# A change to a kernel

A Trainium2 kernel in raw Bass. Each change is traced through the code before it is run; then its result is given, and at the end why.

## The inputs

From the reference program:

~~~python
D_MODEL = 1024
BATCH = 1
SEQ = 256
DEPTH = 2
EXPAND = 2
D_INNER = EXPAND * D_MODEL
POOL_WINDOWS = (2, 4, 8, 16)
N_POOL_GROUPS = len(POOL_WINDOWS)
POOL_GROUP_DIM = D_INNER // N_POOL_GROUPS
HEAD_DIM = 128
N_HEADS = D_INNER // HEAD_DIM
MOBA_BLOCK = 256
MOBA_TOPK = 3
Q_CHUNK = 16
ROPE_THETA = 10000.0
EPS = 1e-6
N_MIXERS = 2
kernel_name = "hybrid_pool_moba_gated"
_drawn_inputs = setup_inputs
def setup_inputs(seed: int = 0) -> dict:
    key = jax.random.key(seed)
    ks = jax.random.split(key, 12)
    f32 = jnp.float32
    nrm = jax.random.normal
    x = nrm(ks[0], (BATCH, SEQ, D_MODEL), f32)
    norm0 = 1.0 + 0.02 * nrm(ks[1], (D_MODEL,), f32)
    w_in0 = nrm(ks[2], (D_MODEL, 2 * D_INNER), f32) * D_MODEL ** -0.5
    w_pool0 = nrm(ks[3], (N_POOL_GROUPS, POOL_GROUP_DIM, POOL_GROUP_DIM), f32) * POOL_GROUP_DIM ** -0.5
    pool_scale0 = 1.0 + 0.02 * nrm(ks[4], (D_INNER,), f32)
    w_out0 = nrm(ks[5], (D_INNER, D_MODEL), f32) * D_INNER ** -0.5
    norm1 = 1.0 + 0.02 * nrm(ks[6], (D_MODEL,), f32)
    w_in1 = nrm(ks[7], (D_MODEL, 4 * D_INNER), f32) * D_MODEL ** -0.5
    q_norm1 = 1.0 + 0.02 * nrm(ks[8], (HEAD_DIM,), f32)
    k_norm1 = 1.0 + 0.02 * nrm(ks[9], (HEAD_DIM,), f32)
    w_out1 = nrm(ks[10], (D_INNER, D_MODEL), f32) * D_INNER ** -0.5
    return {"x": x,
            "norm0": norm0, "w_in0": w_in0, "w_pool0": w_pool0,
            "pool_scale0": pool_scale0, "w_out0": w_out0,
            "norm1": norm1, "w_in1": w_in1, "q_norm1": q_norm1,
            "k_norm1": k_norm1, "w_out1": w_out1}
def setup_inputs(seed=0):
    import zlib
    import numpy as np
    out = dict(_drawn_inputs(seed))
    spreads = {}
    factors = {'norm0': 3.919, 'pool_scale0': 6.169, 'norm1': 8.0, 'q_norm1': 8.0, 'k_norm1': 8.0}
    for name, (base, spread) in spreads.items():
        noise = np.random.default_rng([zlib.crc32(name.encode()), seed]).standard_normal(out[name].shape)
        drawn = base * np.exp(spread * noise) if base else spread * noise
        out[name] = __import__('jax').numpy.asarray(drawn.astype(out[name].dtype))
    for name, factor in factors.items():
        out[name] = (out[name] * factor).astype(out[name].dtype)
    return out
~~~

## The kernel

This version passes the check below. Parts that the changes do not touch are left out, as marked.

~~~python
from contextlib import ExitStack
import numpy as np
import concourse.bass as bass
from concourse import mybir
F32 = mybir.dt.float32
F32R = mybir.dt.float32r
ALU = mybir.AluOpType
ACT = mybir.ActivationFunctionType
AX_X = mybir.AxisListType.X
P = 128
Q = 32
MOVED = 16 * (P // Q)
SEQ = 256
D_MODEL = 1024
D_INNER = 2048
HEAD_DIM = 128
POOL_WINDOWS = (2, 4, 8, 16)
ROPE_THETA = 10000.0
EPS = 1e-6
TT = SEQ // P
KD = D_MODEL // P
KI = D_INNER // P
COLS = 512
GK = 4
GROUPS = D_INNER // COLS
HPG = COLS // HEAD_DIM
RING = 4
EDGE = max(POOL_WINDOWS)
PADDED = EDGE + SEQ
WARM_UP = 15
MASKED = -1e30
NO_MAX = -3.4e38
N_POOL = 4 * GROUPS
# ... lines 34 to 36 left out
N_END = N_OUT1 + 8
OUT1_ORDER = [(0, 0), (0, 1), (1, 0), (1, 1), (0, 2), (1, 2), (0, 3), (1, 3)]
C_COS = 0
C_SIN = C_COS + TT * HEAD_DIM
C_END = C_SIN + TT * HEAD_DIM
def constant_tables():
    edge = np.stack([w / np.minimum(np.arange(EDGE) + 1, w) for w in POOL_WINDOWS]).astype(np.float32)
    edge = np.ascontiguousarray(np.broadcast_to(edge.reshape(1, -1), (P, GROUPS * EDGE)))
    inv = np.float32(ROPE_THETA) ** (-np.arange(0, HEAD_DIM, 2, dtype=np.float32) / np.float32(HEAD_DIM))
    ang = np.arange(SEQ, dtype=np.float32)[:, None] * inv[None, :].astype(np.float32)
    cos, sin = np.cos(ang), np.sin(ang)
    cos2 = np.concatenate([cos, cos], 1).reshape(TT, P, HEAD_DIM).transpose(1, 0, 2)
    sin2 = np.concatenate([-sin, sin], 1).reshape(TT, P, HEAD_DIM).transpose(1, 0, 2)
    table = np.concatenate([cos2.reshape(P, -1), sin2.reshape(P, -1)], 1).astype(np.float32)
    assert table.shape[1] == C_END
    return table, edge
class Chain:
    def __init__(self, eng, sem):
        self.eng, self.sem, self.base, self.made = eng, sem, 0, 0
    def mark(self, ins):
        ins.then_inc(self.sem, 1)
        self.made += 1
        return self.base + self.made
    def wait(self, value):
        self.eng.wait_ge(self.sem, value)
    def done(self, ins):
        self.wait(self.mark(ins))
    def rebase(self, base):
        self.base, self.made = base, 0
def bass_hybrid_trunk(nc, x, w_in0, w_pool0, w_out0, w_in1, w_out1, xT_in, gains_in, qk_gains, table, edge_table,
                      out):
    with ExitStack() as ctx:
        def sb(name, shape, dt=F32):
            return ctx.enter_context(nc.sbuf_tensor(name, shape, dt))
        def sem(name):
            return ctx.enter_context(nc.semaphore(name))
# ... lines 73 to 75 left out
        xs = sb("xs", [P, TT, D_MODEL])
        hT_hi = sb("hT_hi", [P, KD, SEQ], F32R)
        hT_lo = sb("hT_lo", [P, KD, SEQ], F32R)
        aT_hi = sb("aT_hi", [P, KI, SEQ], F32R)
        aT_lo = sb("aT_lo", [P, KI, SEQ], F32R)
        wide = sb("wide", [P, TT, D_INNER])
        uT = sb("uT", [P, HPG, PADDED])
        edges = sb("edges", [P, GROUPS, EDGE])
        rstd_b = sb("rstd_b", [P, SEQ])
        diag = sb("diag", [P, TT, P])
        square_ones = sb("square_ones", [P, P])
        ysb = sb("ysb", [P, 2, TT, COLS])
        k_s = sb("k_s", [P, TT, COLS])
        qkT = sb("qkT", [P, 2, HPG, SEQ])
        probs = sb("probs", [P, 3 * P])
        probsT = sb("probsT", [P, 3 * P])
# ... lines 92 to 97 left out
        ones = sb("ones", [P, 1])
        rstd = sb("rstd", [P, TT])
        rstd_half = sb("rstd_half", [P, TT])
        minus_half = sb("minus_half", [P, 8])
        qk_mean = sb("qk_mean", [P, 2, TT, HPG])
        qk_sum = sb("qk_sum", [P, 2, TT, HPG])
        q_rstd = sb("q_rstd", [P, 2, TT, HPG])
        k_rstd = sb("k_rstd", [P, TT, HPG])
        row_max = sb("row_max", [P, HPG, TT])
        exp_bias = sb("exp_bias", [P, HPG, TT])
        minus_rstd = sb("minus_rstd", [P, 2, TT, HPG])
        row_sum = sb("row_sum", [P, HPG, TT])
        row_inv = sb("row_inv", [P, HPG, TT])
        o_scale = sb("o_scale", [P, HPG, TT])
        qT = qkT[:, 0]
        kT = qkT[:, 1].rearrange("p h s -> p (h s)").rearrange("p (a t h i) -> p t h a i", a=P // Q, t=TT, h=HPG)
        y1_blocks = uT[:, :, :].rearrange("p f s -> p (f s)")[:, 0:TT * COLS]
        sums = [buf.rearrange("p a b n -> p (a b n)")[:, 0:HPG * PADDED].rearrange("p (f s) -> p f s", f=HPG)
                for buf in (ysb[:, :, :, :], qkT[:, :, :, :])]
        pooled = k_s[:, :, :].rearrange("p t n -> p (t n)").rearrange("p (f s) -> p f s", f=HPG)
        zeros = k_s[:, 1, COLS - P:]
        xT = wide[:, :, :].rearrange("p t n -> p (t n)")[:, 2 * D_MODEL:].rearrange("p (k s) -> p k s", k=KD)
        sqT = ysb[:, :, :, :].rearrange("p b t n -> p (b t n)")
        quarters = wide[:, :, :].rearrange("p t n -> p (t n)").rearrange("p (c t n) -> p c t n", c=4, t=TT)
        gate1 = quarters[:, 0]
        scratch = [quarters[:, 1], quarters[:, 2]]
        qk = [quarters[:, 3], k_s[:, :, :]]
        y1 = ysb[:, 0]
        y1T = y1_blocks.rearrange("p (a t h i) -> p a t h i", a=P // Q, t=TT, h=HPG)
        v_s = ysb[:, 1]
        staged = wide[:, :, :].rearrange("p t n -> p (t n)")
        gain_q = staged[:, C_END:C_END + HEAD_DIM]
        gain_k = staged[:, C_END + HEAD_DIM:C_END + 2 * HEAD_DIM]
        acc = [[ctx.enter_context(nc.psum_tensor(f"acc{b}{t}", [P, COLS], F32)) for t in range(TT)] for b in range(2)]
        aux = [ctx.enter_context(nc.psum_tensor(f"aux{i}", [P, COLS], F32)) for i in range(4)]
# ... lines 133 to 149 left out
        sqT_made, sqT_summed = sem("sqT_made"), sem("sqT_summed")
        sumT_made, mean_made = sem("sumT_made"), sem("mean_made")
        sumsq_made, rstd_made = sem("sumsq_made"), sem("rstd_made")
        h_turned, h_hi, h_split = sem("h_turned"), sem("h_hi"), sem("h_split")
        pooled_hi, pooled_split = sem("pooled_hi"), sem("pooled_split")
        tanh_made, gate_made = sem("tanh_made"), sem("gate_made")
        y0_made = sem("y0_made")
        y_turned, y_hi, y_split = sem("y_turned"), sem("y_hi"), sem("y_split")
        x1_made = sem("x1_made")
        qkv_out = [sem("q_out"), sem("k_out"), sem("v_out")]
        summed = [sem("q_summed"), sem("k_summed")]
        squared = [sem("q_squared"), sem("k_squared")]
        qk_scaled = sem("qk_scaled")
        k_rstd_made, k_scaled = sem("k_rstd_made"), sem("k_scaled")
        qk_blocked = [sem("q_blocked"), sem("k_blocked")]
        qT_made = sem("qT_made")
        qkT_landed = [sem("qT_landed"), sem("kT_landed")]
        y1_blocked, y1T_landed = sem("y1_blocked"), sem("y1T_landed")
        qk_stored, y1_stored = [sem("q_stored"), sem("k_stored")], sem("y1_stored")
        scores_ready, bias_made, exp_made = sem("scores_ready"), sem("bias_made"), sem("exp_made")
        p_turned, pT_made, o_ready, y1_made = sem("p_turned"), sem("pT_made"), sem("o_ready"), sem("y1_made")
        out_made, out_stored = sem("out_made"), sem("out_stored")
        dve_chain, pool_chain = sem("dve_chain"), sem("pool_chain")
        between = [nc.dram_tensor(f"between{i}", (P, TT * COLS), F32, kind="Internal").ap() for i in range(3)]
        block = ctx.enter_context(nc.Block())
        def y_tiles(dst, g, t):
            return dst[:, HPG * g:HPG * (g + 1), t * P:(t + 1) * P].rearrange("p h (a i) -> p h a i", i=Q)
        def product_ready(eng, t, i, n):
            if t == 0:
                eng.wait_ge(tile0_ready, i + 1)
            else:
                eng.wait_ge(w_used, n + 1)
        w_in0_v = w_in0.rearrange("(k p) n -> p k n", p=P)
        w_out0_v = w_out0.rearrange("(k p) n -> p k n", p=P)
        w_in1_v = w_in1.rearrange("(k p) n -> p k n", p=P)
        w_out1_v = w_out1.rearrange("(k p) n -> p k n", p=P)
        @block.sync
        def _(sp):
            def load(slot, src, n=None):
                if n is not None:
                    sp.wait_ge(w_split, n - RING + 1)
                sp.dma_start(raw[:, slot, :].rearrange("p (k n) -> p k n", k=GK), src).then_inc(raw_landed[slot], 16)
            def load_in0(j, g, n=None):
                src = w_in0_v[:, (j % 2) * GK:(j % 2 + 1) * GK, bass.ds((j // 2) * D_INNER + g * COLS, COLS)]
                load(j, src, n)
            for i in range(2 * GK):
                n, k = i // GK, i % GK
                sp.dma_start(raw[:, n, k * COLS:(k + 1) * COLS],
                             w_in0_v[:, i, 0:COLS]).then_inc((*piece_landed[n], raw_landed[n])[k], 16)
            load_in0(2, 0)
            load_in0(3, 0)
            sp.dma_start(edges[:, :, :].rearrange("p g n -> p (g n)"), edge_table).then_inc(edges_landed, 16)
            sp.dma_start(staged[:, 0:C_END], table).then_inc(table_landed, 16)
            sp.dma_start(staged[:, C_END:C_END + 2 * HEAD_DIM],
                         qk_gains.partition_broadcast(P)).then_inc(table_landed, 16)
            for g in range(1, GROUPS):
                for j in range(4):
                    load_in0(j, g, 4 * g + j)
            sp.dma_start(xs[:, :, :], x[0].rearrange("(t p) n -> p t n", p=P)).then_inc(x_landed, 16)
            for g in range(GROUPS):
                load(g, w_pool0[g].rearrange("(k p) n -> p k n", p=P), N_POOL + g)
            for h in range(2):
                for q in range(4):
                    load(q, w_out0_v[:, q * GK:(q + 1) * GK, h * COLS:(h + 1) * COLS], N_OUT0 + 4 * h + q)
            def move_blocks(dst, blocks, between, times, stored, landed):
                if times:
                    sp.wait_ge(landed, MOVED * times)
                sp.dma_start(between, blocks).then_inc(stored, 16)
                sp.wait_ge(stored, 16 * (times + 1))
                quadrants = between.rearrange("(a j) (b n) -> b j a n", j=Q, n=2 * P)
                for b in range(P // Q):
                    sp.dma_start(dst[b * Q:(b + 1) * Q, :].rearrange("j (a n) -> j a n", n=2 * P),
                                 quadrants[b]).then_inc(landed, 16)
            def flat(buf):
                return buf.rearrange("p t n -> p (t n)")
            def move_q(g):
                sp.wait_ge(qk_blocked[0], g + 1)
                move_blocks(flat(scratch[0]), flat(scratch[0]), between[0], g, qk_stored[0], qkT_landed[0])
            def move_k(g):
                sp.wait_ge(qk_blocked[1], g + 1)
                sp.wait_ge(scores_ready, HPG * g)
                move_blocks(flat(qkT[:, 1]), flat(scratch[1]), between[1], g, qk_stored[1], qkT_landed[1])
            def move_y1(g):
                sp.wait_ge(y1_blocked, g + 1)
                move_blocks(y1_blocks, y1_blocks, between[2], g, y1_stored, y1T_landed)
            for i in range(8 * GROUPS + 8):
                g, j = divmod(i - 7, 8)
                if i >= 7 and g < GROUPS:
                    if j == 3:
                        move_q(g)
                    if j == 5:
                        move_k(g)
                    if j == 7 and g > 0:
                        move_y1(g - 1)
                if i < 8 * GROUPS:
                    g, j = divmod(i, 8)
                    src = w_in1_v[:, (j % 2) * GK:(j % 2 + 1) * GK, bass.ds((j // 2) * D_INNER + g * COLS, COLS)]
                    load(j % RING, src, N_L1 + 8 * g + j)
                else:
                    h, q = OUT1_ORDER[i - 8 * GROUPS]
                    load(i % RING, w_out1_v[:, q * GK:(q + 1) * GK, h * COLS:(h + 1) * COLS], N_L1 + i)
            for i in range(2 * TT):
                h, t = i // TT, i % TT
                sp.wait_ge(out_made, i + 1)
                sp.dma_start(out[0, t * P:(t + 1) * P, h * COLS:(h + 1) * COLS],
                             ysb[:, h, t, :]).then_inc(out_stored, 16)
            sp.wait_ge(out_stored, 16 * 2 * TT)
        @block.gpsimd
        def _(pool):
            chain = Chain(pool, pool_chain)
            chain.done(pool.memset(ident[:, :], 0.0))
            pool.affine_select(out=ident[:, :], in_=ident[:, :], compare_op=ALU.not_equal, fill=1.0, base=0,
                               pattern=[[-1, P]], channel_multiplier=1).then_inc(ident_made, 1)
            chain.done(pool.memset(minus_half[:, :], -0.5))
            pool.memset(ones[:, :], 1.0)
            pool.memset(square_ones[:, :], 1.0)
            def row_norm():
                chain.done(pool.tensor_scalar(mean[:, :], mean[:, :], 1.0, EPS, ALU.mult, ALU.add))
                chain.done(pool.tensor_tensor(rstd[:, :], mean[:, :], minus_half[:, 0:TT], ALU.pow))
                pool.tensor_scalar(rstd_half[:, :], rstd[:, :], 0.5, 1.0, ALU.mult, ALU.mult).then_inc(rstd_made, 1)
            pool.wait_ge(raw_landed[2], 16)
            pool.tensor_scalar(w_hi[:, 2, 0:2 * COLS], raw[:, 2, 0:2 * COLS], 1.0, 1.0, ALU.mult,
                               ALU.mult).then_inc(half_hi[0], 1)
            pool.wait_ge(mean_made, 1)
            row_norm()
            chain.done(pool.memset(mask[:, :], 0.0))
            chain.done(pool.affine_select(out=mask[:, P:], in_=mask[:, P:], compare_op=ALU.is_ge, fill=MASKED,
                                          base=0, pattern=[[-1, P]], channel_multiplier=1))
            pool.wait_ge(table_landed, 2 * 16)
            half = HEAD_DIM // 2
            chain.done(pool.tensor_scalar(gain_k, gain_k, HEAD_DIM ** 0.5, 1.0, ALU.mult, ALU.mult))
            for i, gain in enumerate((gain_q, gain_k)):
                for t in range(TT):
                    cos = staged[:, C_COS + t * HEAD_DIM:C_COS + (t + 1) * HEAD_DIM]
                    sin = staged[:, C_SIN + t * HEAD_DIM:C_SIN + (t + 1) * HEAD_DIM]
                    pool.tensor_tensor(rope_tab[:, 2 * i, t, :], cos, gain, ALU.mult)
                    pool.tensor_tensor(rope_tab[:, 2 * i + 1, t, 0:half], sin[:, 0:half], gain[:, half:], ALU.mult)
                    last = pool.tensor_tensor(rope_tab[:, 2 * i + 1, t, half:], sin[:, half:], gain[:, 0:half],
                                              ALU.mult)
            last.then_inc(tables_made, 1)
            pool.wait_ge(sumsq_made, 2 * TT)
            chain.done(pool.tensor_tensor(mean[:, :], sumsq[:, :, 0], sumsq[:, :, 1], ALU.add))
            chain.done(pool.tensor_scalar(mean[:, :], mean[:, :], 1.0 / D_MODEL, 1.0, ALU.mult, ALU.mult))
            row_norm()
            def norms(g, i):
                pool.wait_ge(squared[i], g + 1)
                if i == 0 and g >= 2:
                    pool.wait_ge(exp_made, HPG * (g - 1))
                ins = pool.tensor_tensor(q_rstd[:, g % 2] if i == 0 else k_rstd[:, :, :], qk_mean[:, i],
                                         minus_half[:, :].rearrange("p (t h) -> p t h", t=TT), ALU.pow)
                if i == 0:
                    chain.done(ins)
                    pool.tensor_scalar(minus_rstd[:, g % 2], q_rstd[:, g % 2], -1.0, 1.0, ALU.mult,
                                       ALU.mult).then_inc(qk_scaled, 1)
                else:
                    ins.then_inc(k_rstd_made, 1)
            for g in range(GROUPS):
                norms(g, 0)
                norms(g, 1)
        @block.scalar
        def _(act):
            act.dma_start(gains[:, :], gains_in).then_inc(gains_landed, 16)
            for b in range(KD // 2):
                act.dma_start(xT[:, 2 * b:2 * b + 2, :], xT_in[:, 2 * b:2 * b + 2, :]).then_inc(xT_landed[b], 16)
            act.wait_ge(pool_chain, 2)
            act.activation(row_sum[:, 0, 0:1], minus_half[:, 0:1], ACT.Exp)
            def weight_hi(n, slot, landed):
                act.wait_ge(raw_landed[slot], landed)
                act.wait_ge(w_used, n - RING + 1)
                act.activation(w_hi[:, slot, :], raw[:, slot, :], ACT.Copy).then_inc(hi_made, 1)
            def static_hi(n):
                weight_hi(n, n % RING, 16 * (n // RING + 1))
            def turned_hi(dst, f0, bank, turned, made, gain=None):
                act.wait_ge(turned[0], turned[1])
                if gain is None:
                    act.activation(dst[:, bass.ds(f0, 2), :].rearrange("p f s -> p (f s)"), aux[bank][:, :],
                                   ACT.Copy).then_inc(made, 1)
                    return
                for j in range(2):
                    ins = act.activation(dst[:, f0 + j, :], aux[bank][:, j * SEQ:(j + 1) * SEQ], ACT.Copy,
                                         scale=gains[:, gain + f0 + j:gain + f0 + j + 1])
                ins.then_inc(made, 1)
            def squares(t, half):
                act.activation(ysb[:, half, t], xs[:, t, half * COLS:(half + 1) * COLS], ACT.Square,
                               accum_out=sumsq[:, t, half:half + 1]).then_inc(sumsq_made, 1)
            act.wait_ge(gains_landed, 16)
            for i in range(KD):
                n, k = i // GK, i % GK
                if i % 2 == 0:
                    act.wait_ge(xT_landed[i // 2], 16)
                act.activation(hT_hi[:, i, :], xT[:, i, :], ACT.Copy, scale=gains[:, i:i + 1]).then_inc(h0_hi, 1)
                act.wait_ge((*piece_landed[n], raw_landed[n])[k], 16)
                piece = slice(k * COLS, (k + 1) * COLS)
                act.activation(w_hi[:, n, piece], raw[:, n, piece], ACT.Copy).then_inc(piece_hi, 1)
            act.wait_ge(raw_landed[2], 16)
            act.activation(w_hi[:, 2, 2 * COLS:], raw[:, 2, 2 * COLS:], ACT.Copy).then_inc(half_hi[1], 1)
            for b in range(KD // 2):
                act.activation(sqT[:, 2 * b * SEQ:2 * (b + 1) * SEQ],
                               xT[:, 2 * b:2 * b + 2, :].rearrange("p k s -> p (k s)"),
                               ACT.Square).then_inc(sqT_made, 1)
            act.wait_ge(raw_landed[3], 16)
            act.activation(w_hi[:, 3, :], raw[:, 3, :], ACT.Copy).then_inc(hi_made, 1)
            def mean_squares():
                act.wait_ge(sumT_made, 1)
                act.activation(mean[:, :], aux[3][:, 0:TT], ACT.Copy, scale=1.0 / D_MODEL).then_inc(mean_made, 1)
            def pooled_out(g):
                act.wait_ge(pooled_made, g + 1)
                act.activation(aT_hi[:, HPG * g:HPG * (g + 1), :], pooled, ACT.Copy).then_inc(pooled_hi, 1)
            def layer0(g):
                if g == 0:
                    mean_squares()
                static_hi(4 * g + 4)
                if g == 0:
                    act.wait_ge(rstd_spread, 1)
                    act.activation(rstd_b[:, :], aux[2][:, 0:SEQ], ACT.Copy).then_inc(rstd_b_made, 1)
                static_hi(4 * g + 5)
                static_hi(4 * g + 6)
# ... lines 367 to 376 left out
            def y0_hi(g):
                for b in range(2):
                    turned_hi(aT_hi, HPG * g + 2 * b, 2 * (g % 2) + b, (y_turned, 2 * g + b + 1), y_hi, gain=2 * KD)
# ... lines 380 to 385 left out
            def h1_hi(half):
                for t in range(TT):
                    act.wait_ge(x1_made, TT * half + t + 1)
                    if half == 0 and t == 0:
                        act.wait_ge(rstd_made, 1)
                    squares(t, half)
                for b in range(2):
                    turned_hi(hT_hi, 4 * half + 2 * b, 2 * half + b, (h_turned, 2 * half + b + 1), h_hi, gain=KD)
# ... lines 394 to 398 left out
            def exp_scores(g, h):
                act.wait_ge(bias_made, HPG * g + h + 1)
                if h > 0:
                    act.wait_ge(p_turned, HPG * g + h)
                act.activation(probs[:, 0:P], aux[h % 2][:, 0:P], ACT.Exp, bias=exp_bias[:, h, 0:1],
                               scale=q_rstd[:, g % 2, 0, h:h + 1], accum_out=row_sum[:, h, 0:1])
                act.activation(probs[:, P:3 * P], aux[h % 2][:, P:3 * P], ACT.Exp, bias=exp_bias[:, h, 1:2],
                               scale=q_rstd[:, g % 2, 1, h:h + 1], accum_out=row_sum[:, h, 1:2]).then_inc(exp_made, 1)
            def probs_out(g, h):
                act.wait_ge(p_turned, HPG * g + h + 1)
                if h > 0:
                    act.wait_ge(o_ready, HPG * g + h)
                act.activation(probsT[:, :], aux[2][:, 0:3 * P], ACT.Copy).then_inc(pT_made, 1)
            def qkv_evacuate(g, which, first=False):
                if first:
                    pass
                elif which < 2:
                    act.wait_ge(qk_blocked[which], g)
                else:
                    act.wait_ge(o_ready, HPG * g)
                dst = (*qk, v_s)[which]
                for t in range(TT):
                    product_ready(act, t, 14 + 4 * g + which, N_L1 + 8 * g + 2 * which + 1)
                    ins = act.activation(dst[:, t, :], acc[which % 2][t][:, :], ACT.Copy, scale=rstd[:, t:t + 1])
                    ins.then_inc(qkv_out[which], 1)
                if which < 2:
                    act.wait_ge(qkv_out[which], TT * (g + 1))
                    if g > 0:
                        act.wait_ge(qkT_landed[which], MOVED * g)
                    for t in range(TT):
                        for h in range(HPG):
                            tile = slice(h * HEAD_DIM, (h + 1) * HEAD_DIM)
                            ins = act.activation(scratch[which][:, t, tile], dst[:, t, tile], ACT.Square,
                                                 accum_out=qk_sum[:, which, t, h:h + 1])
                    ins.then_inc(summed[which], 1)
                    act.wait_ge(summed[which], g + 1)
                    act.activation(qk_mean[:, which], qk_sum[:, which], ACT.Copy,
                                   bias=HEAD_DIM * EPS).then_inc(squared[which], 1)
            def scale_k(g):
                act.wait_ge(k_rstd_made, g + 1)
                for t in range(TT):
                    for h in range(HPG):
                        tile = k_s[:, t, h * HEAD_DIM:(h + 1) * HEAD_DIM]
                        ins = act.activation(tile, tile, ACT.Copy, scale=k_rstd[:, t, h:h + 1])
                ins.then_inc(k_scaled, 1)
            def tanh_z(g, first):
                for t in range(TT):
                    product_ready(act, t, 17 + 4 * g, N_L1 + 8 * g + 7)
                    if not first:
                        act.wait_ge(y1_made, HPG * g)
                    act.activation(gate1[:, t, :], acc[1][t][:, :], ACT.Tanh,
                                   scale=rstd_half[:, t:t + 1]).then_inc(tanh_made, 1)
            def lay_q(g):
                act.wait_ge(qkT_landed[0], MOVED * (g + 1))
                act.wait_ge(scores_ready, HPG * g)
                moved = scratch[0].rearrange("p t n -> p (t n)").rearrange("p (a t h i) -> p t h a i", a=P // Q, t=TT,
                                                                           h=HPG)
                for t in range(TT):
                    act.activation(qT[:, :, t * P:(t + 1) * P].rearrange("p h (a i) -> p h a i", i=Q), moved[:, t], ACT.Copy).then_inc(qT_made, 1)
            def y1_hi(g):
                act.wait_ge(y1T_landed, MOVED * (g + 1))
                for t in range(TT):
                    act.activation(y_tiles(aT_hi, g, t), y1T[:, :, t].rearrange("p a h i -> p h a i"),
                                   ACT.Copy).then_inc(y_hi, 1)
            def y1_hi_last():
                for b in range(2):
                    turned_hi(aT_hi, HPG * last + 2 * b, b, (y_turned, 8 + b + 1), y_hi)
            def layer1(g, attend):
                def w(j):
                    weight_hi(N_L1 + 3 + 8 * g + j, (N_L1 + 3 + j) % RING, 16 * ((N_L1 + 3 + j) // RING + 1) + 32 * g)
                w(0)
                if attend:
                    exp_scores(g - 1, 0)
                qkv_evacuate(g, 0, not attend)
# ... lines 473 to 479 left out
                    probs_out(g - 1, 1)
                qkv_evacuate(g, 1, not attend)
                w(3)
                if attend:
                    exp_scores(g - 1, 3)
                    probs_out(g - 1, 2)
                w(4)
                if attend:
                    probs_out(g - 1, 3)
                scale_k(g)
                w(5)
                qkv_evacuate(g, 2, not attend)
                if g >= 2:
                    y1_hi(g - 2)
                w(6)
                lay_q(g)
                w(7)
                tanh_z(g, not attend)
            h1_hi(1)
            act.wait_ge(rstd_made, 2)
            layer1(0, attend=False)
            for g in range(1, GROUPS):
                layer1(g, attend=True)
            last = GROUPS - 1
            for n in range(N_OUT1 + 3, N_END):
                static_hi(n)
                j = n - N_OUT1 - 3
                if j < HPG:
                    exp_scores(last, j)
                if 1 <= j <= HPG:
                    probs_out(last, j - 1)
# ... lines 511 to 514 left out
        def _(pe):
# ... lines 516 to 544 left out
            def u_tile(f):
                return acc[0][f // 2][:, (f % 2) * SEQ:(f % 2 + 1) * SEQ]
            def early_granule(n):
                for k, i, f in [(k, i, f) for k in range(GK) for i in range(3) for f in range(HPG)]:
# ... lines 549 to 557 left out
                    ins = pe.matmul(u_tile(f), w[:, n, c:c + P], src[:, GK * n + k, :],
                                    start=(n, i, k, f % 2) == (0, 0, 0, 0), stop=(n, i, k) == (1, 2, GK - 1),
                                    skip_group_check=True)
                    if n == 1 and i == 2 and k == GK - 1 and f == 1:
                        ins.then_inc(tile0_ready, 1)
                ins.then_inc(w_used, 1)
            def u_granule(g, j):
# ... lines 565 to 580 left out
                ins.then_inc(w_used, 1)
            def turn(dst_banks, src, made, tiles=range(HPG)):
                for f in tiles:
                    for t in range(TT):
                        c = (f % 2) * SEQ + t * P
                        ins = pe.transpose(aux[dst_banks[f // 2]][:, c:c + P], src[:, t, f * P:(f + 1) * P],
                                           ident[:, :])
                    if f % 2:
                        ins.then_inc(made, 1)
            pe.wait_ge(zeros_made, 1)
            for _ in range(WARM_UP):
                pe.matmul(acc[1][1][:, 0:P], zeros, zeros, start=True, stop=True)
            early_granule(0)
            early_granule(1)
            def sum_tokens():
                pe.wait_ge(sqT_summed, 1)
                for t in range(TT):
                    ins = pe.matmul(aux[3][:, t:t + 1], sqT[:, t * P:(t + 1) * P], ones[:, :], start=True, stop=True)
                ins.then_inc(sumT_made, 1)
            def h_needed(base):
                def need(k):
                    if k % 2 == 0:
                        pe.wait_ge(h_split, base + k // 2 + 1)
                return need
            def spread_rstd():
                pe.wait_ge(diag_made, 1)
                for t in range(TT):
                    ins = pe.matmul(aux[2][:, t * P:(t + 1) * P], square_ones[:, :], diag[:, t, :], start=True, stop=True)
                ins.then_inc(rstd_spread, 1)
            def layer0(g):
                if g > 0:
                    u_granule(g, 0)
                    u_granule(g, 1)
                for j in (2, 3):
                    granule(4 * g + j, j, 1, (gate_made, TT * g) if g else None, hT_hi, hT_lo, GK * (j % 2),
                            first=j == 2, last=j == 3, halves=g == 0 and j == 2,
                            mid=(sum_tokens, spread_rstd)[j - 2] if g == 0 else None, mid_at=5 - j)
            for g in range(GROUPS):
                layer0(g)
            def turn_y0(g):
                pe.wait_ge(y0_made, g + 1)
                if g >= 2:
                    pe.wait_ge(y_split, 2 * (g - 1))
                turn((2 * (g % 2), 2 * (g % 2) + 1), ysb[:, g % 2], y_turned)
            pe.wait_ge(ident_made, 1)
            for g in range(GROUPS):
                free = (y0_made, g - 1) if g >= 2 else ((u_made, gate_made)[g], TT * GROUPS)
                pe.wait_ge(pooled_split, g + 1)
                granule(N_POOL + g, g, g % 2, free, aT_hi, aT_lo, HPG * g, first=True, last=True)
                if g > 0:
                    turn_y0(g - 1)
            def turn_x1(half):
                pe.wait_ge(x1_made, TT * (half + 1))
                turn((2 * half, 2 * half + 1), xs[:, :, half * COLS:(half + 1) * COLS], h_turned)
            for half in range(2):
                for q in range(4):
                    pe.wait_ge(y_split, 2 * (q + 1))
                    granule(N_OUT0 + 4 * half + q, q, half, (y0_made, 3 + half), aT_hi, aT_lo, GK * q,
                            first=q == 0, last=q == 3)
                    if (half, q) == (0, 0):
                        turn_y0(GROUPS - 1)
                    if (half, q) == (1, 0):
                        turn_x1(0)
            def scores(g, h):
                pe.wait_ge(qT_made, TT * (g + 1))
                pe.wait_ge(qkT_landed[1], MOVED * (g + 1))
                if HPG * g + h < 2:
                    pe.wait_ge(h_split, 4)
                else:
                    pe.wait_ge(exp_made, HPG * g + h - 1)
                s = aux[h % 2]
                pe.matmul(s[:, 0:P], qT[:, h, 0:P], kT[:, 0, h], start=True, stop=True)
                pe.matmul(s[:, P:3 * P], qT[:, h, P:SEQ], kT[:, :, h], start=True, stop=True).then_inc(scores_ready, 1)
            def turn_probs(g, h):
                pe.wait_ge(exp_made, HPG * g + h + 1)
                if h > 0:
                    pe.wait_ge(pT_made, HPG * g + h)
                for i in range(3):
                    ins = pe.transpose(aux[2][:, i * P:(i + 1) * P], probs[:, i * P:(i + 1) * P], ident[:, :])
                ins.then_inc(p_turned, 1)
            def values(g, h):
                pe.wait_ge(pT_made, HPG * g + h + 1)
                pe.wait_ge(qkv_out[2], TT * (g + 1))
                if h > 0:
                    pe.wait_ge(y1_made, HPG * g + h)
                v = [v_s[:, t, h * P:(h + 1) * P] for t in range(TT)]
                pe.matmul(aux[3][:, 0:P], probsT[:, 0:P], v[0], start=True, stop=True)
                pe.matmul(aux[3][:, P:2 * P], probsT[:, P:2 * P], v[0], start=True, stop=False)
                pe.matmul(aux[3][:, P:2 * P], probsT[:, 2 * P:3 * P], v[1], start=False,
                          stop=True).then_inc(o_ready, 1)
            def attend(g, j):
                if j < HPG:
                    scores(g, j)
                if 2 <= j < HPG + 2:
                    values(g, j - 2)
                if 1 <= j < HPG + 1:
                    turn_probs(g, j - 1)
            def layer1(g, first):
                for j in range(8):
                    which = j // 2
                    free = {0: (x1_made, TT) if first else (qkv_out[2], TT * g),
                            1: (x1_made, 2 * TT) if first else (gate_made, TT * (GROUPS + g)),
                            2: (qkv_out[0], TT * (g + 1)), 3: (qkv_out[1], TT * (g + 1))}[which]
                    granule(N_L1 + 8 * g + j, j % RING, which % 2, free, hT_hi, hT_lo,
                            GK * (j % 2), first=j % 2 == 0, last=j % 2 == 1,
                            need=h_needed(0) if first and j < 2 else None,
                            mid=(lambda: turn_x1(1)) if first and j == 0 else None)
                    if not first:
                        attend(g - 1, j)
            layer1(0, first=True)
            for g in range(1, GROUPS):
                layer1(g, first=False)
            last = GROUPS - 1
            def turn_y1_last(b):
                pe.wait_ge(y1_made, HPG * last + 2 * b + 2)
                pe.wait_ge(exp_made, HPG * last + 3 + b)
                turn((0, 1), y1, y_turned, tiles=(2 * b, 2 * b + 1))
            def y_needed(k):
                if k % 2 == 0:
                    pe.wait_ge(y_split, 8 + (k // 2 + 1 if k >= HPG * last else 2 * (k // HPG) + 2))
# ... lines 701 to 708 left out
        def _(dve):
            chain = Chain(dve, dve_chain)
            dve.memset(zeros, 0.0).then_inc(zeros_made, 1)
            def weight_lo(n, slot):
                dve.wait_ge(hi_made, n - RING + 2)
                dve.tensor_tensor(w_lo[:, slot, :], raw[:, slot, :], w_hi[:, slot, :].bitcast(F32),
                                  ALU.subtract).then_inc(w_split, 1)
            def turned_lo(dst, hi_src, f0, bank, hi_sem, hi_count, made, gain=None):
                dve.wait_ge(hi_sem, hi_count)
                if gain is None:
                    dve.tensor_tensor(dst[:, bass.ds(f0, 2), :].rearrange("p f s -> p (f s)"), aux[bank][:, :],
                                      hi_src[:, bass.ds(f0, 2), :].bitcast(F32).rearrange("p f s -> p (f s)"),
                                      ALU.subtract).then_inc(made, 1)
                    return
                for j in range(2):
                    ins = dve.scalar_tensor_tensor(dst[:, f0 + j, :], aux[bank][:, j * SEQ:(j + 1) * SEQ],
                                                   gains[:, gain + f0 + j:gain + f0 + j + 1],
                                                   hi_src[:, f0 + j, :].bitcast(F32), ALU.mult, ALU.subtract)
                ins.then_inc(made, 1)
            def part_lo(n, a, b, made):
                part = slice(a * COLS, b * COLS)
                return dve.tensor_tensor(w_lo[:, n, part], raw[:, n, part], w_hi[:, n, part].bitcast(F32),
                                         ALU.subtract).then_inc(made, 1)
            def piece_lo(n, k):
                dve.wait_ge(piece_hi, GK * n + k + 1)
                part_lo(n, k, k + 1, piece_split if k < GK - 1 else w_split)
            for i in range(KD):
                piece_lo(i // GK, i % GK)
                dve.wait_ge(h0_hi, i + 1)
                dve.scalar_tensor_tensor(hT_lo[:, i, :], xT[:, i, :], gains[:, i:i + 1],
                                         hT_hi[:, i, :].bitcast(F32), ALU.mult, ALU.subtract).then_inc(h0_split, 1)
            dve.wait_ge(half_hi[0], 1)
            part_lo(2, 0, 2, half_split)
# ... lines 742 to 752 left out
            def u_out(g):
                for t in range(TT):
                    product_ready(dve, t, 2 * g, 4 * g + 1)
                    if t == 0:
                        dve.wait_ge(*((pooled_made, g) if g else (rstd_b_made, 1)))
                    dve.tensor_tensor(uT[:, 2 * t:2 * t + 2, EDGE:], acc[0][t][:, :].rearrange("p (f s) -> p f s", f=2),
                                      rstd_b[:, :].unsqueeze(1).to_broadcast([P, 2, SEQ]), ALU.mult).then_inc(u_made, 1)
            def pooled_out(g):
                dve.wait_ge(u_made, TT * (g + 1))
# ... lines 762 to 773 left out
                dve.scalar_tensor_tensor(pooled, sums[g % 2][:, :, EDGE:], 1.0 / POOL_WINDOWS[g], uT[:, :, EDGE:],
                                         ALU.mult, ALU.subtract).then_inc(pooled_made, 1)
            def pooled_rest(g):
                dve.wait_ge(pooled_hi, g + 1)
                tiles = slice(HPG * g, HPG * (g + 1))
                dve.tensor_tensor(aT_lo[:, tiles, :], pooled, aT_hi[:, tiles, :].bitcast(F32),
                                  ALU.subtract).then_inc(pooled_split, 1)
# ... lines 781 to 805 left out
            def y0_lo(g):
                for b in range(2):
                    turned_lo(aT_lo, aT_hi, HPG * g + 2 * b, 2 * (g % 2) + b, y_hi, 2 * g + b + 1, y_split,
                              gain=2 * KD)
# ... lines 810 to 826 left out
            def x1(half):
                dve.wait_ge(x_landed, 16)
                for t in range(TT):
                    product_ready(dve, t, 12 + half, N_OUT0 + 4 * half + 3)
                    s = xs[:, t, half * COLS:(half + 1) * COLS]
                    ins = dve.tensor_tensor(s, acc[half][t][:, :], s, ALU.add)
                    ins.then_inc(x1_made, 1)
            def h1_lo(half):
                for b in range(2):
                    turned_lo(hT_lo, hT_hi, 4 * half + 2 * b, 2 * half + b, h_hi, 2 * half + b + 1, h_split,
                              gain=KD)
# ... lines 838 to 845 left out
            def head_max(g, h):
                dve.wait_ge(qk_scaled, g + 1)
                dve.wait_ge(scores_ready, HPG * g + h + 1)
                s = aux[h % 2]
                dve.tensor_tensor_reduce(s[:, 0:P], s[:, 0:P], mask[:, P:], 1.0, NO_MAX, ALU.add, ALU.max,
                                         row_max[:, h, 0:1])
                chain.done(dve.tensor_tensor_reduce(s[:, P:3 * P], s[:, P:3 * P], mask[:, :], 1.0, NO_MAX,
                                                    ALU.add, ALU.max, row_max[:, h, 1:2]))
                dve.tensor_tensor(exp_bias[:, h, :], row_max[:, h, :], minus_rstd[:, g % 2, :, h],
                                  ALU.mult).then_inc(bias_made, 1)
            def head_out(g, h):
                dve.wait_ge(exp_made, HPG * g + h + 1)
                chain.done(dve.reciprocal(row_inv[:, h, :], row_sum[:, h, :]))
                chain.done(dve.tensor_tensor(o_scale[:, h, :], row_inv[:, h, :], rstd_half[:, :], ALU.mult))
                dve.wait_ge(o_ready, HPG * g + h + 1)
                if g > 0:
                    dve.wait_ge(y1_blocked, g)
                for t in range(TT):
                    ins = dve.scalar_tensor_tensor(y1[:, t, h * P:(h + 1) * P], aux[3][:, t * P:(t + 1) * P],
                                                   o_scale[:, h, t:t + 1], gate1[:, t, h * P:(h + 1) * P],
                                                   ALU.mult, ALU.mult)
                ins.then_inc(y1_made, 1)
            def blocks(dst, src):
                return dve.transpose(dst.rearrange("p (b n i) -> p n b i", b=P // Q, i=Q),
                                     src.rearrange("p t n -> p (t n)").rearrange("p (n b i) -> p n b i", b=P // Q, i=Q))
            half = HEAD_DIM // 2
            def rope(g, i):
# ... lines 873 to 884 left out
                chain.done(dve.tensor_tensor(qk[i], qk[i], scratch[i], ALU.add))
                blocks(scratch[i].rearrange("p t n -> p (t n)"), qk[i]).then_inc(qk_blocked[i], 1)
            def y1_turn(g):
                dve.wait_ge(y1_made, HPG * (g + 1))
                if g > 0:
                    dve.wait_ge(y_split, 8 + 2 * g)
                blocks(y1_blocks, y1).then_inc(y1_blocked, 1)
            def gate_z(g):
                for t in range(TT):
                    dve.wait_ge(tanh_made, TT * (GROUPS + g) + t + 1)
                    ins = dve.scalar_tensor_tensor(gate1[:, t, :], gate1[:, t, :], 1.0, acc[1][t][:, :],
                                                   ALU.add, ALU.mult)
                    ins.then_inc(gate_made, 1)
            def y1_lo_bank(g, b):
                turned_lo(aT_lo, aT_hi, HPG * g + 2 * b, b, y_hi, 8 + 2 * g + b + 1, y_split)
            def y1_lo(g):
                for t in range(TT):
                    dve.wait_ge(y_hi, 8 + 2 * g + t + 1)
                    dve.tensor_tensor(y_tiles(aT_lo, g, t), y1T[:, :, t].rearrange("p a h i -> p h a i"),
                                      y_tiles(aT_hi, g, t).bitcast(F32), ALU.subtract).then_inc(y_split, 1)
            def layer1(g, attend):
                def w(j):
                    weight_lo(N_L1 + 3 + 8 * g + j, (N_L1 + 3 + j) % RING)
# ... lines 908 to 963 left out
_INS = ["x", "w_in0", "w_pool0", "w_out0", "w_in1", "w_out1"]
def kernel(**inputs):
# ... lines 966 to 978 left out
    for name, a in laid_out:
        arrays[f"in_{name}_dram"] = a
        args.append(nc.dram_tensor(f"in_{name}_dram", a.shape, _mybir.dt.from_np(a.dtype), kind="ExternalInput").ap())
    args.append(nc.dram_tensor("out_0_dram", (1, SEQ, D_MODEL), F32, kind="ExternalOutput").ap())
# ... lines 983 to 986 left out
~~~

## The check

Each version is built for the chip and then run in the instruction-level simulator with its race detector on. The run must end, and the outputs must be finite and agree with the reference within bounds. A version can fail by a data race, a semaphore race, a deadlock, NaN or inf, wrong values, a read of memory that it has not written, or a refusal by the build. The simulator fills memory that was never written with NaN and refuses most reads of bytes that still belong to an earlier tile.

## Change 1, to the kernel above

~~~diff
--- before.py
+++ after.py
@@ -110,7 +110,7 @@
         row_inv = sb("row_inv", [P, HPG, TT])
         o_scale = sb("o_scale", [P, HPG, TT])
         qT = qkT[:, 0]
-        kT = qkT[:, 1].rearrange("p h s -> p (h s)").rearrange("p (a t h i) -> p t h a i", a=P // Q, t=TT, h=HPG)
+        kT = qkT[:, 1]
         y1_blocks = uT[:, :, :].rearrange("p f s -> p (f s)")[:, 0:TT * COLS]
         sums = [buf.rearrange("p a b n -> p (a b n)")[:, 0:HPG * PADDED].rearrange("p (f s) -> p f s", f=HPG)
                 for buf in (ysb[:, :, :, :], qkT[:, :, :, :])]
@@ -162,15 +162,14 @@
         qk_scaled = sem("qk_scaled")
         k_rstd_made, k_scaled = sem("k_rstd_made"), sem("k_scaled")
         qk_blocked = [sem("q_blocked"), sem("k_blocked")]
-        qT_made = sem("qT_made")
-        qkT_landed = [sem("qT_landed"), sem("kT_landed")]
+        qkT_made = [sem("qT_made"), sem("kT_made")]
         y1_blocked, y1T_landed = sem("y1_blocked"), sem("y1T_landed")
-        qk_stored, y1_stored = [sem("q_stored"), sem("k_stored")], sem("y1_stored")
+        y1_stored = sem("y1_stored")
         scores_ready, bias_made, exp_made = sem("scores_ready"), sem("bias_made"), sem("exp_made")
         p_turned, pT_made, o_ready, y1_made = sem("p_turned"), sem("pT_made"), sem("o_ready"), sem("y1_made")
         out_made, out_stored = sem("out_made"), sem("out_stored")
         dve_chain, pool_chain = sem("dve_chain"), sem("pool_chain")
-        between = [nc.dram_tensor(f"between{i}", (P, TT * COLS), F32, kind="Internal").ap() for i in range(3)]
+        between = [nc.dram_tensor(f"between{i}", (P, TT * COLS), F32, kind="Internal").ap() for i in range(1)]
         block = ctx.enter_context(nc.Block())
         def y_tiles(dst, g, t):
             return dst[:, HPG * g:HPG * (g + 1), t * P:(t + 1) * P].rearrange("p h (a i) -> p h a i", i=Q)
@@ -222,23 +221,12 @@
                                  quadrants[b]).then_inc(landed, 16)
             def flat(buf):
                 return buf.rearrange("p t n -> p (t n)")
-            def move_q(g):
-                sp.wait_ge(qk_blocked[0], g + 1)
-                move_blocks(flat(scratch[0]), flat(scratch[0]), between[0], g, qk_stored[0], qkT_landed[0])
-            def move_k(g):
-                sp.wait_ge(qk_blocked[1], g + 1)
-                sp.wait_ge(scores_ready, HPG * g)
-                move_blocks(flat(qkT[:, 1]), flat(scratch[1]), between[1], g, qk_stored[1], qkT_landed[1])
             def move_y1(g):
                 sp.wait_ge(y1_blocked, g + 1)
-                move_blocks(y1_blocks, y1_blocks, between[2], g, y1_stored, y1T_landed)
+                move_blocks(y1_blocks, y1_blocks, between[0], g, y1_stored, y1T_landed)
             for i in range(8 * GROUPS + 8):
                 g, j = divmod(i - 7, 8)
                 if i >= 7 and g < GROUPS:
-                    if j == 3:
-                        move_q(g)
-                    if j == 5:
-                        move_k(g)
                     if j == 7 and g > 0:
                         move_y1(g - 1)
                 if i < 8 * GROUPS:
@@ -291,6 +279,14 @@
             chain.done(pool.tensor_tensor(mean[:, :], sumsq[:, :, 0], sumsq[:, :, 1], ALU.add))
             chain.done(pool.tensor_scalar(mean[:, :], mean[:, :], 1.0 / D_MODEL, 1.0, ALU.mult, ALU.mult))
             row_norm()
+            def place_blocks(dst, blocks, made):
+                for a in range(P // Q):
+                    for b in range(P // Q):
+                        to = dst[b * Q:(b + 1) * Q].rearrange("p h (t a i) -> p a t h i", t=TT, i=Q)[:, a]
+                        at = blocks[a * Q:(a + 1) * Q, b * 2 * P:(b + 1) * 2 * P].rearrange("p (t h i) -> p t h i", t=TT,
+                                                                                            h=HPG)
+                        ins = pool.tensor_scalar(to, at, 1.0, 1.0, ALU.mult, ALU.mult)
+                ins.then_inc(made, 1)
             def norms(g, i):
                 pool.wait_ge(squared[i], g + 1)
                 if i == 0 and g >= 2:
@@ -305,7 +301,16 @@
                     ins.then_inc(k_rstd_made, 1)
             for g in range(GROUPS):
                 norms(g, 0)
+                pool.wait_ge(qk_blocked[0], g + 1)
+                pool.wait_ge(scores_ready, HPG * g)
+                pool.wait_ge(qk_scaled, g + 1)
+                place_blocks(qT, scratch[0].rearrange("p t n -> p (t n)"), qkT_made[0])
+                pool.wait_ge(qkT_made[0], g + 1)
                 norms(g, 1)
+                pool.wait_ge(qk_blocked[1], g + 1)
+                pool.wait_ge(k_rstd_made, g + 1)
+                place_blocks(kT, scratch[1].rearrange("p t n -> p (t n)"), qkT_made[1])
+                pool.wait_ge(qkT_made[1], g + 1)
         @block.scalar
         def _(act):
             act.dma_start(gains[:, :], gains_in).then_inc(gains_landed, 16)
@@ -424,7 +429,7 @@
                 if which < 2:
                     act.wait_ge(qkv_out[which], TT * (g + 1))
                     if g > 0:
-                        act.wait_ge(qkT_landed[which], MOVED * g)
+                        act.wait_ge(qkT_made[which], g)
                     for t in range(TT):
                         for h in range(HPG):
                             tile = slice(h * HEAD_DIM, (h + 1) * HEAD_DIM)
@@ -448,13 +453,6 @@
                         act.wait_ge(y1_made, HPG * g)
                     act.activation(gate1[:, t, :], acc[1][t][:, :], ACT.Tanh,
                                    scale=rstd_half[:, t:t + 1]).then_inc(tanh_made, 1)
-            def lay_q(g):
-                act.wait_ge(qkT_landed[0], MOVED * (g + 1))
-                act.wait_ge(scores_ready, HPG * g)
-                moved = scratch[0].rearrange("p t n -> p (t n)").rearrange("p (a t h i) -> p t h a i", a=P // Q, t=TT,
-                                                                           h=HPG)
-                for t in range(TT):
-                    act.activation(qT[:, :, t * P:(t + 1) * P].rearrange("p h (a i) -> p h a i", i=Q), moved[:, t], ACT.Copy).then_inc(qT_made, 1)
             def y1_hi(g):
                 act.wait_ge(y1T_landed, MOVED * (g + 1))
                 for t in range(TT):
@@ -492,7 +490,6 @@
                 if g >= 2:
                     y1_hi(g - 2)
                 w(6)
-                lay_q(g)
                 w(7)
                 tanh_z(g, not attend)
             h1_hi(1)
@@ -642,15 +639,15 @@
                     if (half, q) == (1, 0):
                         turn_x1(0)
             def scores(g, h):
-                pe.wait_ge(qT_made, TT * (g + 1))
-                pe.wait_ge(qkT_landed[1], MOVED * (g + 1))
+                pe.wait_ge(qkT_made[0], g + 1)
+                pe.wait_ge(qkT_made[1], g + 1)
                 if HPG * g + h < 2:
                     pe.wait_ge(h_split, 4)
                 else:
                     pe.wait_ge(exp_made, HPG * g + h - 1)
                 s = aux[h % 2]
-                pe.matmul(s[:, 0:P], qT[:, h, 0:P], kT[:, 0, h], start=True, stop=True)
-                pe.matmul(s[:, P:3 * P], qT[:, h, P:SEQ], kT[:, :, h], start=True, stop=True).then_inc(scores_ready, 1)
+                pe.matmul(s[:, 0:P], qT[:, h, 0:P], kT[:, h, 0:P], start=True, stop=True)
+                pe.matmul(s[:, P:3 * P], qT[:, h, P:SEQ], kT[:, h, :], start=True, stop=True).then_inc(scores_ready, 1)
             def turn_probs(g, h):
                 pe.wait_ge(exp_made, HPG * g + h + 1)
                 if h > 0:
~~~

### Trace

1. Hunks in order.
 - `kT` becomes `qkT[:, 1]`, viewed as [P, HPG, SEQ].
 - `qT_made`, `qkT_landed` and `qk_stored` go. `qkT_made` (two semaphores) comes. `between` shrinks to one DRAM tensor.
 - `move_q` and `move_k` go from the sync queue. `move_y1` uses `between[0]`.
 - Pool gains `place_blocks` (16 `tensor_scalar` copies, scratch to qkT) and waits on `qk_blocked`, `scores_ready`, `qk_scaled`, `k_rstd_made` and itself.
 - `qkv_evacuate` waits on `qkT_made[which], g`.
 - `lay_q` and its call go.
 - `scores` waits on `qkT_made` and indexes `kT[:, h, ...]`.

2. Layout. The old path set moved[32b+j, 256a+n] = blocks[32a+j, 256b+n], with n = (t h i), and read column (a t h i) as token t*128+a*32+i of head h. The new `at` is `blocks[a*Q:(a+1)*Q, b*2*P:(b+1)*2*P]` split (t h i). `to` is partitions 32b..32b+31 with "p h (t a i) -> p a t h i" indexed at a.
 - First trip a=0, b=0: partitions 0-31 to 0-31, tokens 0-31 and 128-159 of four heads.
 - Middle trip a=1, b=2: partitions 32-63, columns 512-767, go to partitions 64-95, tokens 32-63 and 160-191.
 - Last trip a=3, b=3: partitions 96-127, columns 768-1023, go to partitions 96-127, tokens 96-127 and 224-255.
 The 16 targets tile 128 partitions by 1024 columns once. Same mapping as before.

3. Key indices. Old `kT[:, 0, h]` was (a i), 128 tokens of t=0; new `kT[:, h, 0:P]` is the same. Old `kT[:, :, h]` was (t a i); new `kT[:, h, :]` is the same 256 tokens in the same order. The score shapes [128,128] and [128,256] stay, and aux banks are unchanged.

4. Operand legality. Each copy is fp32, SBUF to SBUF, with 32 partitions starting at 0, 32, 64 or 96. Shapes are [32, 2, 4, 32] on both sides. The target has steps t 128, h 256, i 1, so three free dims plus partition. The Trainium skill (SBUF) asks that partitions come from dim 0 alone; both slices step one row there. No PSUM operand reaches GpSimd. The skill does not say that input and output quadrants must match for a one-input instruction; its rule about different quadrants concerns two SBUF inputs on VectorE. The form `tensor_scalar(..., 1.0, 1.0, ALU.mult, ALU.mult)` is already in use on Pool, and multiplying by 1.0 keeps fp32 values.

5. Does `ins.then_inc(made, 1)` on the sixteenth copy cover the first fifteen? The Trainium skill (GPSIMD) says completion needs all eight cores, idle ones included, and a core starts N+1 only after finishing its share of N. So all earlier shares have been done when the count rises. The copies do not read each other's output, so the skill's warning on consecutive Pool instructions does not bite. Covered.

6. Who writes scratch before the first read? `blocks(scratch[i]..., qk[i]).then_inc(qk_blocked[i], 1)` on the Vector engine; Pool waits `qk_blocked[i], g + 1`: 1 for g=0, 3 for g=2, 4 for g=3. Written and waited on.

7. Who overwrites scratch afterwards? The ACT squares of group g+1, after `act.wait_ge(qkT_made[which], g)`. At g=1 the wait is 1, which is Pool's finished placing of group 0. At g=3 it is 3. `rope` is partly left out and writes scratch too. Its scratch writes must already follow the squares of the same group, since both write the same bytes in the passing code, and the squares follow Pool.

8. qkT reuse. Pool waits `scores_ready, HPG * g`: 0, 4, 8, 12. At g=1, four heads of group 0 have been scored before qT is overwritten; kT is placed later on the same queue, so the same wait precedes it. The layer 0 `sums[1]` alias of qkT is Vector work issued before `rope`; the chain to Pool passes through `qk_blocked`, as the old chain did through the sync queue. `scores(g, h)` waits g+1 on both semaphores before reading either half.

9. Waits lost with `lay_q` and the moves. The PE no longer learns, through `qT_made`, that ACT has passed w(6). Places that could have leaned on it:
 - aux[2] in `turn_probs(g, 0)`: `exp_made` 4g+1 comes after `probs_out(g-1, 3)` in ACT order.
 - aux[3] in `values(g, 0)`: the granule wait on `gate_made` follows `tanh_z`, which waits `y1_made, HPG * g`. For g=0, `h_split, 4` is waited on in `scores`.
 - v_s: explicit `qkv_out[2]`.
 - probsT for `probs_out(g, 0)`: ACT waited `o_ready, HPG * g` in `qkv_evacuate(g, 2)`.
 Each holds without the removed block. The sync queue's loads keep their own `w_split` waits.

10. Pool's small tensors. `q_rstd[:, g % 2]` still waits `exp_made, HPG * (g - 1)`. `qk_mean` of group g+1 is written after ACT's `scale_k(g)`, which waits `k_rstd_made, g + 1`, later than both pows. No reuse opens up.

11. Deadlock question: Pool now holds back `norms(g, 1)` until `scores_ready` 4g and `qk_blocked[0]` g+1. At g=1, head 3 of group 0 needs `exp_made` 2, from ACT `exp_scores(0, 0)` and `(0, 1)`. These need `bias_made`, which needs `qk_scaled` 1, already raised. ACT first needs Pool's delayed result at `scale_k(1)`, after `exp_scores(0, 3)` and `probs_out(0, 3)`, which already need head 3's scores. So this wait closes no cycle, for g=2 and 3 likewise. At g=0 it is a wait for 0.

12. The other half: `scale_k(g)` now needs `rope(g, 0)` finished, through Pool. `scale_k` precedes ACT w(5), so the Vector engine would have to reach `rope(g, 0)` before it waits for w(5) or `k_scaled`. The Vector `layer1` body is left out and is not guessed at. What prints: the sync queue called `move_q` (8g+10) two load places before `move_k`, ahead of the load for w(7). This agrees with an early rope for q, but does not prove it.

13. Semaphores. `qkT_made[i]` is incremented by Pool alone, one per group to 4, and all waits are monotone. The self-waits follow their own increments. `move_y1` is the sole user of `between[0]`, with its `stored` and `landed` counts unchanged (16 per store, 64 per move). Five semaphores leave, two come.

14. Weighing. The layout matches, and reuse is ordered in both directions. The riskiest new access is Pool's write into qT while PE may still score the previous group; `pool.wait_ge(scores_ready, HPG * g)` closes it. The remaining doubt is the unseen place of `rope(g, 0)` and the quadrant shift on Pool. The forecast is that the version passes.

Verdict before the run: it passes the check (chance of passing: 80 in 100).

### Result

The version passed the check. It also gave the right result on a Trainium2 chip.

## Why change 1 passed

A near version failed with a data race:

~~~text
RaceCondition: Serialization hazard (Pool instruction with Q7 core 2 writing SBUF partitions 32-47 then Pool instruction with Q7 core 0 writing SBUF partitions 32-47): the earlier instruction is Pool instruction #36 and engine Pool is only synchronized with Pool instructions through #35 when the current instruction issues; two Q7 cores both reading, or both writing, the same 16 SBUF partitions at the same time can corrupt data and hang the Pool engine (seen on trn2 hardware). Make the Pool engine wait for the earlier instruction's completion before it issues the current one.
Earlier instruction:
[cut]
~~~

From that version to this one:

~~~diff
--- before.py
+++ after.py
@@ -304,8 +304,12 @@
                 pool.wait_ge(qk_blocked[0], g + 1)
                 pool.wait_ge(scores_ready, HPG * g)
+                pool.wait_ge(qk_scaled, g + 1)
                 place_blocks(qT, scratch[0].rearrange("p t n -> p (t n)"), qkT_made[0])
+                pool.wait_ge(qkT_made[0], g + 1)
                 norms(g, 1)
                 pool.wait_ge(qk_blocked[1], g + 1)
+                pool.wait_ge(k_rstd_made, g + 1)
                 place_blocks(kT, scratch[1].rearrange("p t n -> p (t n)"), qkT_made[1])
+                pool.wait_ge(qkT_made[1], g + 1)
         @block.scalar
         def _(act):
~~~

The copies in `place_blocks` cover 32 partitions, starting at 0, 32, 64 or 96, and Pool's Q7 cores are counted from the operand's start partition (a settled rule). So core 0 serves partitions 32-47 in a copy that starts at 32, while core 2 serves them in a 128-partition instruction such as those in `norms`. Two cores both reading, or both writing, the same 16 partitions is the hazard that the message states. It concerns partitions, so different buffers do not help.

Inside one `place_blocks` call each 16-partition chunk keeps its core (0 or 1), so those copies need no wait. The danger lies where full-width and 32-partition work meet, and four added waits cover this:
- `pool.wait_ge(qk_scaled, g + 1)` before the q copies
- `pool.wait_ge(qkT_made[0], g + 1)` after them, before `norms(g, 1)`
- `pool.wait_ge(k_rstd_made, g + 1)` before the k copies
- `pool.wait_ge(qkT_made[1], g + 1)` before the next `norms`

The near version lacked all four. Its earlier instruction, #36 with core 2, is likely the `minus_rstd` write: the pow before it is closed by `chain.done`, which fits "only synchronized ... through #35". The later one is likely the first copy to partitions 32-63. The part of the message that is printed does not name the pair. Versions lacking just one wait: not run.

The trace in hindsight. The forecast was right. Steps 2, 3 and 8 decided it: the mapping matches and `scores_ready` protects qT and kT. 

The core hazard was not reached. Step 5 tested the copies against each other, which holds, but not against the full-width `norms` instructions. Step 13 counted the self-waits without their purpose, and step 14 named `scores_ready` as the key line.

Steps 7, 9 and 12 lean on left-out bodies: `rope`, `granule` and the Vector `layer1`. The pass settles step 12's doubt about the place of `rope(g, 0)` for the run. The chip run gave the right result despite the partition shift that step 14 left open.

To carry over. When Pool instructions with different start partitions follow each other, work out which Q7 core, counted from each operand's start, serves each 16-partition chunk. Where the core changes between two reads or two writes of a chunk, check for a wait or an explicit drain that covers the earlier instruction's completion, even if the buffers differ.
